# A change to a kernel

A Trainium2 kernel in raw Bass. Each change is traced through the code before it is run; then its result is given, and at the end why.

## The inputs

From the reference program:

~~~python
D_MODEL = 1024
BATCH = 1
SEQ = 256
DEPTH = 2
GRID_W = 64
CTX_LEN = 256
N_BRANCH = 3
BRANCH_W = 1024
Q_BLOCK = 128
EPS = 1e-6
ROPE_BASE = 10000.0
NEG_INF = -1e30
MLA_HEADS = 8
MLA_NOPE = 64
MLA_ROPE = 32
MLA_V = 128
MLA_Q_RANK = 384
MLA_KV_RANK = 256
DIFF_HEADS = 8
DIFF_HD = 64
DIFF_V = 2 * DIFF_HD
SWA_HEADS = 16
SWA_KV_HEADS = 4
SWA_GROUP = SWA_HEADS // SWA_KV_HEADS
SWA_HD = 64
WINDOW = 128
IN_SPLITS = (MLA_Q_RANK, MLA_KV_RANK, MLA_ROPE,
             DIFF_HEADS * 2 * DIFF_HD, DIFF_HEADS * 2 * DIFF_HD, DIFF_HEADS * DIFF_V,
             SWA_HEADS * SWA_HD, SWA_KV_HEADS * SWA_HD, SWA_KV_HEADS * SWA_HD,
             N_BRANCH * BRANCH_W, N_BRANCH * D_MODEL)
D_IN = sum(IN_SPLITS)
DEPTH_2 = 4
N_MIXERS = 3
CHUNK = 128
A_WIDTH = 2 * D_MODEL
A_GROUPS = 8
A_GROUP_DIM = A_WIDTH // A_GROUPS
HEAD_DIM = 128
B_HEADS = D_MODEL // HEAD_DIM
B_PATTERNS = ((128, 1), (512, 4), (2048, 16))
N_B_GROUPS = len(B_PATTERNS)
B_WIDTH = B_HEADS * HEAD_DIM
def setup_inputs(seed=0):
    out = dict(first_inputs(seed))
    for name, value in second_inputs(seed + 1).items():
        if name != "x":
            out[name + "_2"] = value
    return out
def setup_inputs(seed=0):
    import zlib
    import numpy as np
    out = dict(_drawn_inputs(seed))
    spreads = {}
    factors = {'b_mod': 3.304,
     'norm_g': 3.666,
     'mla_q_norm': 8.0,
     'mla_kv_norm': 8.0,
     'diff_subln': 6.383,
     'swa_sink': 8.0,
     'b_q_gain_2': 5.345,
     'b_k_gain_2': 6.35}
    for name, (base, spread) in spreads.items():
        noise = np.random.default_rng([zlib.crc32(name.encode()), seed]).standard_normal(out[name].shape)
        drawn = base * np.exp(spread * noise) if base else spread * noise
        out[name] = __import__('jax').numpy.asarray(drawn.astype(out[name].dtype))
    for name, factor in factors.items():
        out[name] = (out[name] * factor).astype(out[name].dtype)
    return out
~~~

## The kernel

This version passes the check below. Parts that the changes do not touch are left out, as marked.

~~~python
import math
from contextlib import ExitStack
import concourse.bass as bass
import numpy as np
from concourse import mybir
F32 = mybir.dt.float32
F32R = mybir.dt.float32r
ALU = mybir.AluOpType
ACT = mybir.ActivationFunctionType
AX_X = mybir.AxisListType.X
P = 128
D = 1024
KD = D // P
# ... lines 14 to 21 left out
SH, SG, SD = 16, 4, 64
OFF_QC, OFF_KV, OFF_DQ, OFF_DK, OFF_DV = 0, 384, 672, 1696, 2720
OFF_SQ, OFF_SKV, OFF_Z, OFF_GM = 3744, 4768, 5280, 8352
# ... lines 25 to 29 left out
PART_SLOTS = 4
KT = 2
# ... lines 32 to 35 left out
PT_SLOTS = {0: 3, 1: 3, 2: 4}
# ... lines 37 to 63 left out
    def up(self, name, key=None):
        self.count[name] = self.count.get(name, 0) + 1
        self.seen[name, key] = (name, self.count[name])
        return self.sem(name), 1
# ... lines 68 to 71 left out
    def at(self, name, key=None):
        if not self.known:
            return self.sem(name), 1
        other, value = self.known[name, key]
        if other == "emptied":
            return self.emptied(value)
        return self.sem(other), value
# ... lines 79 to 90 left out
    def empties(self, key):
        return self.sem(f"bank{self.bank(key)[0]}_emptied"), 1
class Unit:
    def __init__(self, kind, key, tiles, left, src, rows, col, width, **more):
        self.kind, self.key, self.tiles, self.left, self.width = kind, key, tiles, left, width
        kt = rows // P
        self.chunks = [(src, k, min(KT, kt - k), col, width) for k in range(0, kt, KT)]
        self.kt = kt
        self.more = more
        self.at = []
        self.riders = []
        self.pfirst = self.plast = None
def plan():
# ... lines 104 to 106 left out
    def gemm(*args, **more):
        return place(Unit(*args, **more))
    riding = [(sums, m) for sums in (modulation_unit(*lj) for lj in SUMMED) for m in range(D // (P * KT))]
    def place(u):
        u.pfirst = len(to_split)
        for n, chunk in enumerate(u.chunks):
            u.at.append(len(chunks))
            if u.kind != "mod":
                to_split.append(len(chunks))
            chunks.append(chunk)
            if u.key in CARRIERS and n % 2:
                sums, m = riding.pop(0)
                sums.at.append(len(chunks))
                u.riders.append((n, sums, m))
                chunks.append(sums.chunks[m])
        u.plast = len(to_split) - 1
        steps.append(("gemm", u, None))
        if u.riders and u.riders[-1][2] == len(u.riders[-1][1].chunks) - 1:
            steps.append(("modulation",) + u.riders[-1][1].key[1:])
        return u
# ... lines 127 to 131 left out
    for l in (0, 1):
        qt = ALL_TILES if l == 0 else LAT_TILES
        w_in = ("w_in", l)
# ... lines 135 to 170 left out
        gemm("z", ("z", l, 0, 0), qt, ("h", l), w_in, D, OFF_Z, 512, j=0, l=l, r=0, head=(l, 0, qt))
        with_turn(pend.pop(0))
        def finish(r):
            if r:
                gemm("z", ("z", l, r, 0), qt, ("h", l), w_in, D, OFF_Z + D * r, 512, j=0, l=l, r=r, tail=(l, r, qt))
            gemm("z", ("z", l, r, 1), qt, ("h", l), w_in, D, OFF_Z + D * r + 512, 512, j=1, l=l, r=r,
                 tail=None if r else (l, r, qt))
            for j in range(2):
                if r == 2 and j == 1:
# ... lines 180 to 192 stand in the diff
        for name, col, tiles in (("dq", OFF_DQ, qt), ("dk", OFF_DK, ALL_TILES)):
            for j in range(2):
                pend.append(gemm("rope", (name, l, j), tiles, ("h", l), w_in, D, col + 512 * j, 512, j=j, name=name))
                if len(pend) > 1:
                    with_turn(pend.pop(0))
        for j in range(2):
            if j:
                steps.append(("attend_first", l, 1, qt))
            gemm("value", ("dv", l, j), ALL_TILES, ("h", l), w_in, D, OFF_DV + 512 * j, 512, j=j,
# ... lines 202 to 300 left out
VALUE = {0: MV, 1: 2 * DHD, 2: SD}
# ... lines 302 to 311 left out
def program(nc, dram, out, known):
    ctx = ExitStack()
    with ctx:
        S = Signals(nc, ctx, known)
# ... lines 316 to 318 left out
        def place(name, shape, dt=F32, at=None):
            size = 4 * int(np.prod(shape[1:]))
            where = top[0] if at is None else at
            if at is None:
                top[0] += (size + 31) // 32 * 32
            return nc.alloc_sbuf_tensor_at(name, shape, dt, offset=where)
        X_AT = top[0]
        X = place("x", [P, 4, D])
        H_AT = top[0]
        HH = place("h_high", [P, KD, 512], F32R)
        HL = place("h_low", [P, KD, 512], F32R)
        RAW = place("w_raw", [P, RAW_SLOTS, KT, 512])
        WH_AT = top[0]
        WH = place("w_high_part", [P, PART_SLOTS, KT, 512], F32R)
        WL = place("w_low_part", [P, PART_SLOTS, KT, 512], F32R)
# ... lines 334 to 336 left out
        MODROW = PTS[:, 1024:1280]
        RT = place("rope_tmp", [P, 512])
        R = top[0]
        K16 = 16384
# ... lines 341 to 349 left out
        KL_Y = place("k_low_by_y", [P, 4, 512], F32R, at=R + 3 * K16)
        KL_ACC = place("k_low_by_acc", [P, 4, 512], F32R, at=R + 4 * K16)
        KL_K = place("k_low_by_k", [P, 4, 512], F32R, at=R + K16 + K16 // 2)
        V = place("v", [P, 4, D], at=R + 2 * K16)
        WINDOW = V[:, 0:2, 256:768]
        PTS_V = V[:, 2, 256:768]
# ... lines 356 to 361 stand in the diff
        CH = place("c_high", [P, 5, 512], F32R, at=R + 3 * K16)
# ... lines 363 to 368 stand in the diff
        SUMS_V = place("mod_sums_by_v", [P, 2, 512], at=R + 2 * K16 + 3 * K16 // 4)
        AH = place("acc_high", [P, KD, 512], F32R, at=H_AT + K16)
        AL = place("acc_low", [P, KD, 512], F32R, at=R + 3 * K16)
        JUNK4 = place("update_junk", [P, 4, D], at=R)
        JUNK = place("squares_junk", [P, 2, D], at=R)
        U = place("a_u", [P, 2, 2048], at=R)
        VV = place("a_v", [P, 2, 2048], at=R + K16)
        WIDEH = place("wide_high", [P, 16, 256], F32R, at=R + 2 * K16)
# ... lines 377 to 379 left out
        WST = place("a_ws_turned", [P, 8, P], at=R + 4 * K16 + 12288)
        QTB = place("b_q_turned", [P, NBG, BH, 256], at=R)
        KTB = place("b_k_turned", [P, NBG, BH, 256], at=R + 24576)
# ... lines 383 to 387 left out
        XC = place("c_x", [P, 2, 2048], at=R)
        YC = place("c_y", [P, 2, 2048], at=R + K16)
        MT = place("c_pool_matrix", [P, 4, 384], at=R + 4 * K16)
        IDENT = place("ident", [P, P])
# ... lines 392 to 399 left out
        COND = place("cond", [P, KD, 2])
# ... lines 401 to 423 left out
        banks = [ctx.enter_context(nc.psum_tensor(f"bank{b}", [P, 512], F32)) for b in range(8)]
# ... lines 425 to 433 left out
        def turned_at(r, n):
            slot = n % PT_SLOTS[r]
# ... lines 436 to 479 left out
        def left_high_low(left, k, t):
# ... lines 481 to 489 left out
            if left[0] == "pool":
                return WIDEH[:, 4 * left[1] + k, c:c + P], WIDEL[:, 4 * left[1] + k, c:c + P]
            s = slice(P * t, P * t + P)
            if left[0] == "c":
                return CH[:, k, s], CL[:, k, s]
            if left[0] == "ckv":
                return CH[:, 3 + k, s], CL[:, 3 + k, s]
# ... lines 497 to 502 stand in the diff
            if left[0] == "h" and left[1] < 2:
                return S.at("spare_read", ("turn", "h", left[1], k))
            if left[0] == "h":
                return S.emptied(("turn", "h2", left[1] - 2, k // 2))
            if left[0] == "c":
                return S.emptied(("turn", "c", left[1], k))
            if left[0] == "ckv":
# ... lines 510 to 515 stand in the diff
                return S.emptied(("turn", "by", k // 2))
            if left[0] == "wide":
                return S.emptied(("turn", "wide", left[1], k // 2))
            return S.emptied(("turn", "pool", 2 * left[1] + k // 2))
        def gate(l, s, j):
            if l:
# ... lines 522 to 546 left out
        acc_spill = nc.dram_tensor("acc_spill", [P, 4 * D], F32, kind="Internal").ap()
        block = ctx.enter_context(nc.Block())
        @block.sync
        def _(sp):
            def rows(name, src, at, count, which):
                sp.dma_start(ROWS[at:at + count, which, :], src).then_inc(S.sem("cond_landed"), 16)
            def weights(c):
# ... lines 554 to 557 left out
                _, _, kt, _, width = chunks[c]
                raw, (landed, _) = landing(c)
                sp.dma_start(raw[:, 0:kt, 0:width], chunk_src(c)).then_inc(landed, 16)
# ... lines 561 to 574 left out
        def _(pool):
            nc.gpsimd.memset(ONES[:, :], 1.0).then_inc(*S.up("ones"))
            def load(dst, src, name):
                pool.dma_start(dst, src).then_inc(S.sem(name), 16)
            def rows(name, src, at, count, which):
                load(ROWS[at:at + count, which, :], src, "rows_landed")
            def mix_maps(l, qt):
# ... lines 582 to 587 left out
                for n, (t, h) in enumerate(todo):
# ... lines 589 to 593 left out
                    nc.gpsimd.tensor_tensor(p0, p0, p1, ALU.add).then_inc(*S.up("maps_mixed", (l, t, h)))
                    S.same("probs", (l, 1, t, h), "maps_mixed")
            def sliding(l, qt):
                for t in qt:
                    for g in range(2):
# ... lines 599 to 603 left out
                        nc.gpsimd.tensor_tensor(ES[:, t % 2, hs], SINK[:, l, hs], NM[:, first:first + 8, 0],
                                                ALU.add).then_inc(*S.up("sink_moved", (l, t, g)))
# ... lines 606 to 625 left out
            for n in range(2):
                load(CSH[:, n, :, :], dram["k_rope_hd"][n].rearrange("(t p) f -> p t f", p=P), "tables_landed")
                load(CSB[:, n, :, :], dram["k_rope_b"][n].rearrange("(t p) f -> p t f", p=P), "tables_landed")
            for l in range(2):
                for n, name in enumerate(("diff_lq1", "diff_lk1", "diff_lq2", "diff_lk2")):
                    load(LAMV[:, l, n, :], dram[name][l:l + 1, :].to_broadcast([P, 64]), "small_landed")
                load(SINK[:, l, :], dram["swa_sink"][l:l + 1, :].to_broadcast([P, SH]), "small_landed")
# ... lines 633 to 644 stand in the diff
                pool.wait_ge(*S.filled(("s", 0, 2, ALL_TILES[-1], h, 0)))
            for t in ALL_TILES:
                x = dram["ctx"] if t in CTX_TILES else dram["x"]
                load(X[:, t, :], x[0, P * (t % 2):P * (t % 2) + P, :], f"x{t}_back")
            mix_maps(1, LAT_TILES)
            load_window(1, LAT_TILES)
# ... lines 651 to 662 left out
            pool.wait_ge(*S.filled(("turn", "acc", 1, KD - 1)))
# ... lines 664 to 677 left out
        def _(pe):
# ... lines 679 to 694 left out
            def once(event):
                sem, value = event
                if (str(sem), value) not in waited:
                    waited.add((str(sem), value))
# ... lines 699 to 702 left out
            def gemm(u, turned):
# ... lines 704 to 718 left out
                for n, (src, k0, kt, col, width) in enumerate(u.chunks):
# ... lines 720 to 733 left out
                    if u.more.get("tail") and n == 3 and u.more["r"] == 2:
                        turn_out(u.more["l"], u.more["tail"][2][-1], 1)
                    c = u.at[n]
                    pe.wait_ge(*S.at("w_low", c))
                    slot = part_of[c] % PART_SLOTS
                    for t in u.tiles:
                        if n == 0:
                            open_banks[t] = take("wide", (u.key, t))
                        b = open_banks[t]
# ... lines 743 to 750 stand in the diff
                            mm = pe.matmul(o, low, wh, start=False, stop=(k == u.kt - 1))
                        if n == len(u.chunks) - 1:
                            mm.then_inc(*fills(b))
                            if t == u.tiles[-1]:
                                S.same("w_used", c, f"bank{b}_filled")
                        elif t == u.tiles[-1]:
                            mm.then_inc(*S.up("w_used", c))
                if turned and not turns_inside(u):
                    turn_qk(turned)
            def ride(u, n, pool="out"):
# ... lines 761 to 770 left out
                for kk in range(KT):
                    for half in range(2):
                        a = 32 * (2 * kk + half)
                        mm = pe.matmul(banks[b][a:a + 2, 0:256], COND[:, k0 + kk, :],
                                       raw[:, kk, 256 * half:256 * half + 256], start=(n == 0), stop=last)
                if last:
                    mm.then_inc(*fills(b))
                    S.same("w_used", c, f"bank{b}_filled")
                else:
                    mm.then_inc(*S.up("w_used", c))
            def turn(key, parts, pool="turn", after=()):
# ... lines 782 to 784 left out
                for src, col in parts:
                    p, m = src.shape
                    mm = pe.transpose(banks[b][0:m, col:col + p], src, IDENT[0:p, 0:p])
                mm.then_inc(*fills(b))
# ... lines 789 to 808 left out
            def sum_up(l, j):
# ... lines 810 to 812 left out
                for f in range(4):
                    for s in summed_sides(l, j):
                        mm = pe.matmul(banks[b][:, 2 * f + s:2 * f + s + 1], mod_sums(l, j)[:, s, P * f:P * f + P],
                                       ONES[:, 0:1], start=True, stop=True)
                mm.then_inc(*fills(b))
            def select(l, j, pool):
# ... lines 819 to 821 left out
                for f in range(4):
                    mm = pe.matmul(banks[b][:, 2 * f:2 * f + 2], MODROW[0:98, P * (f % 2):P * (f % 2) + P],
                                   SEL[0:98, f // 2, :], start=True, stop=True)
                mm.then_inc(*fills(b))
# ... lines 826 to 846 left out
            def turn_qk(u):
                width, pieces = qk_parts(u)
# ... lines 849 to 864 left out
            def attend(l, r, qt, start=FIRST, stop=None):
                todo = items(l, r, qt)
                width = VALUE[r]
                for i in range(start, stop or len(todo)):
# ... lines 869 to 902 left out
                    if r < 2 and i >= PV_LAG:
# ... lines 904 to 914 left out
                        for n, kt in enumerate(kts):
                            mm = pe.matmul(banks[open_bank][:, width * gn:width * gn + width],
                                           pt[:, P * n:P * n + P], V[:, kt, vcol:vcol + width],
                                           start=(n == 0), stop=(n == len(kts) - 1))
                        if gn == GROUP[r] - 1:
                            mm.then_inc(*fills(open_bank))
                            S.same("pt_used", (l, r, n_item), f"bank{open_bank}_filled")
                        else:
                            mm.then_inc(*S.up("pt_used", (l, r, n_item)))
            def pair_values(l, todo, n):
# ... lines 925 to 934 left out
                for k, kt in enumerate(kts):
                    for m in range(2):
                        mm = pe.matmul(banks[b][64 * m:64 * m + 64, cols], V[:, kt, vcol:vcol + SD],
                                       turned_at(2, n + m)[:, P * k:P * k + P],
                                       start=(k == 0), stop=(k == len(kts) - 1))
                if h % 8 == 6:
                    mm.then_inc(*fills(b))
                    for m in range(2):
                        S.same("pt_used", (l, 2, n + m), f"bank{b}_filled")
                else:
                    mm.then_inc(*S.up("pt_used", (l, 2, n)))
# ... lines 946 to 951 left out
            def head_norm(l, qt):
                pass
            def turn_y(l, r, qt):
                for half in range(2):
                    turn_late(1 + half, [(("turn", "y", l, r, k), [(Y[:, t, P * k:P * k + P], P * t) for t in qt],
# ... lines 957 to 962 stand in the diff
            def gates(l, kinds):
                for s in kinds:
                    for j in range(2):
                        pe.wait_ge(*S.at("diag", (l, s, j)))
                        once(S.at("ones"))
                        b = take("out", ("gate", l, s, j))
                        n = 2 * s + j
                        pe.matmul(banks[b][:, :], ONES[:, :], stage(n), start=True, stop=True).then_inc(*fills(b))
# ... lines 971 to 982 left out
            def a_mix(i, j):
# ... lines 984 to 987 left out
                for t in LAT_TILES:
                    for g in range(0, 8, 2):
                        b = take("turn4", ("mix", i, t, g))
                        for q in range(2):
                            mm = pe.matmul(banks[b][:, 256 * q:256 * q + 256], WST[:, g + q, :],
                                           VV[:, t - 2, 256 * (g + q):256 * (g + q) + 256], start=True, stop=True)
                        mm.then_inc(*fills(b))
# ... lines 995 to 1006 left out
            def b_scores(i, t, h):
# ... lines 1008 to 1010 left out
                for g in range(NBG):
                    if g == 2 and t == 3:
                        mm.then_inc(*fills(b))
                        b = take(pool, ("bs", t, h, 1))
                    o = banks[b][:, nk * g:nk * g + nk] if not (g == 2 and t == 3) else banks[b][:, 0:nk]
                    mm = pe.matmul(o, QTB[:, g, h, P * (t - 2):P * (t - 2) + P], KTB[:, g, h, 0:nk],
                                   start=True, stop=True)
                mm.then_inc(*fills(b))
# ... lines 1019 to 1025 left out
            def b_attend():
                todo = [(t, h) for t in LAT_TILES for h in range(BH)]
                open_bank = None
                for i in range(FIRST, len(todo) + B_LAG + 1):
# ... lines 1030 to 1039 left out
                    if i > B_LAG:
# ... lines 1041 to 1052 left out
                        for q in range(3 * n):
                            mm = pe.matmul(banks[open_bank][:, P * (h % 4):P * (h % 4) + P], pt[:, P * q:P * q + P],
                                           VB[:, q // n, q % n, P * h:P * h + P],
                                           start=(q == 0), stop=(q == 3 * n - 1))
                        if h % 4 == 3:
                            mm.then_inc(*fills(open_bank))
                            S.same("b_pt_used", n_item, f"bank{open_bank}_filled")
                        else:
                            mm.then_inc(*S.up("b_pt_used", n_item))
# ... lines 1062 to 1068 left out
            def c_pool(q):
# ... lines 1070 to 1072 left out
                for h in range(2):
                    b = take("turn4", ("turn", "pool", 2 * q + h))
                    for n in range(2):
# ... lines 1076 to 1079 left out
                        mm = pe.matmul(o[:, P:256], XC[:, 1, c:c + P], MT[:, q, 256:384], start=False, stop=True)
                    mm.then_inc(*fills(b))
# ... lines 1082 to 1095 left out
        def _(act):
# ... lines 1097 to 1106 left out
            def link(ins):
                ins.then_inc(*S.up("scalar_step"))
                act.wait_ge(*S.nth("scalar_step", S.count["scalar_step"]))
            def prepare(upto):
                while prepared[0] < min(upto, len(to_split)):
                    n = prepared[0]
                    c = to_split[n]
                    _, _, kt, _, width = chunks[c]
# ... lines 1115 to 1117 left out
                    nc.scalar.activation(WH[:, n % PART_SLOTS, 0:kt, 0:width], raw[:, 0:kt, 0:width],
                                         ACT.Copy).then_inc(*S.up("w_high", c))
# ... lines 1120 to 1126 left out
            def gemm(u, turned):
                if turned and turns_inside(u):
                    prepare(u.plast + PART_SLOTS - 1)
                    turn_qk(turned)
                    turned = None
                if u.kind == "mod":
                    if u.key[2] == 3:
                        prepare(1)
                    take_modulation(u.key)
                    if u.key[2] == 3:
                        prepare(2)
                    return
                prepare(u.plast + PART_SLOTS)
                for n, t in enumerate(u.tiles):
                    take_out(u, t)
                    if turned:
                        turn_piece(turned, n)
                if turned:
                    for n in range(len(u.tiles), len(turned.tiles)):
                        turn_piece(turned, n)
                if u.key in before_norm:
                    prepare(u.plast + PART_SLOTS + 1)
                if u.key[0] == "z" and u.key[2:] == (0, 0):
                    load_table(ACT.Exp)
# ... lines 1151 to 1156 left out
            def x_scale(u, t):
                if u.left[0] != "h" or u.left[1] < 2:
                    return {}
                if ("rstd", u.left[1]) not in known_rstd:
                    known_rstd.add(("rstd", u.left[1]))
                    act.wait_ge(*S.at("rstd", u.left[1]))
                return {"scale": RSTD[:, t - 2:t - 1]}
            def take_out(u, t):
                w = u.width
                for key in ((u.key, t),):
# ... lines 1167 to 1214 left out
                    elif u.kind == "value":
                        j = u.more["j"]
                        nc.scalar.copy(V[:, t, 512 * j:512 * j + w], src[:, 0:w]).then_inc(*S.empties(key))
                    elif u.kind == "z" and u.key[2:] == (0, 0):
                        nc.scalar.activation(ACC[:, t, 0:512], src[:, :],
                                             ACT.Sigmoid).then_inc(*S.up("z_sigmoid", key))
                    elif u.kind in ("z", "a_z"):
# ... lines 1222 to 1230 stand in the diff
                                             **x_scale(u, t)).then_inc(*S.up("a_v_out", key))
                        nc.scalar.activation(take_spare(), src[:, :], ACT.Square,
                                             accum_out=STAT[:, 0, 4 * (t - 2) + j:4 * (t - 2) + j + 1], **x_scale(u, t)
                                             ).then_inc(*S.empties(key))
                    elif u.kind == "a_u":
                        j = u.more["j"]
# ... lines 1237 to 1252 left out
                    elif u.kind == "b_z":
                        j = u.more["j"]
                        nc.scalar.activation(YB[:, t - 2, 512 * j:512 * j + 512], src[:, :],
                                             ACT.Sigmoid, **x_scale(u, t)).then_inc(*S.up("b_sigmoid", key))
# ... lines 1257 to 1260 left out
                    elif u.kind == "c_z":
                        j = u.more["j"]
                        nc.scalar.activation(YC[:, t - 2, 512 * j:512 * j + 512], src[:, :],
                                             ACT.Sigmoid, **x_scale(u, t)).then_inc(*S.up("c_sigmoid", key))
# ... lines 1265 to 1268 left out
            def condition():
# ... lines 1270 to 1272 left out
                nc.scalar.activation(SIGC[:, :, :], src, ACT.Sigmoid).then_inc(*S.empties("cond"))
# ... lines 1274 to 1305 left out
            def turn_h(l, half):
                for k in range(KD) if half else ():
# ... lines 1308 to 1319 left out
                    nc.scalar.activation(HH[:, k, :], dst, ACT.Copy).then_inc(*S.up("turned_high", key))
            def split_h(which):
                for k in which:
# ... lines 1323 to 1326 left out
                    if k % 4 != 2:
# ... lines 1328 to 1333 left out
                        if k % 4 == 0:
                            last.then_inc(*S.up("turned_high", key))
# ... lines 1336 to 1338 left out
                    nc.scalar.activation(HH[:, k, :], dst, ACT.Copy).then_inc(*S.up("turned_high", key))
                    if k > 4:
                        prepare(k - 3)
            def high(key, dst, src, scale=None):
# ... lines 1343 to 1347 left out
                ins.then_inc(*S.up("turned_high", key))
# ... lines 1349 to 1383 left out
            def turn_piece(u, n):
                width, pieces = qk_parts(u)
                for t in u.tiles[n:n + 1]:
# ... lines 1387 to 1397 left out
                    nc.scalar.activation(hi, src, ACT.Copy, scale=scale or 1.0).then_inc(*S.up("turned_high", key))
# ... lines 1399 to 1466 left out
            def turn_y(l, r, qt):
                a = P * qt[0]
                for k in range(KD):
                    if k == 4:
                        prepare(by_key[("gm", l, r, 1)].pfirst + 1 + PART_SLOTS)
                    key = ("turn", "y", l, r, k)
                    col = VEC["subln"] + l
                    high(key, YH[:, k, a:512], ps(key)[:, a:512], scale=VCOL[:, col:col + 1] if r == 1 else None)
            def turn_acc(l, qt, half):
                if half == 0:
                    prepare(by_key[("t", l, 2, 1)].pfirst + 1 + PART_SLOTS)
# ... lines 1478 to 1483 stand in the diff
                for i in range(FIRST):
                    b_exponential(i, LAT_TILES[0], i)
            def b_exponential(i, t, h):
                nk = NBG * P * (t - 1)
                pr = STG[:, 768 * (i % 4):768 * (i % 4) + nk]
# ... lines 1489 to 1515 left out
            def turn_wide(i, q):
                for h in range(2):
                    k = 4 * q + 2 * h
                    key = ("turn", "wide", i, k // 2)
                    if i == 2:
# ... lines 1521 to 1525 left out
                        last.then_inc(*S.up("turned_high", key))
# ... lines 1527 to 1574 left out
        def _(dve):
# ... lines 1576 to 1581 left out
            def link(ins):
                ins.then_inc(*S.up("vector_step"))
                dve.wait_ge(*S.nth("vector_step", S.count["vector_step"]))
            def prepare(upto):
                while prepared[0] < min(upto, len(to_split)):
                    c = to_split[prepared[0]]
                    _, _, kt, _, width = chunks[c]
# ... lines 1589 to 1593 left out
                    v.tensor_tensor(WL[:, s, 0:kt, 0:width], raw[:, 0:kt, 0:width],
                                    WH[:, s, 0:kt, 0:width].bitcast(F32), ALU.subtract).then_inc(*S.up("w_low", c))
# ... lines 1596 to 1598 left out
            def add_modulation(c, sums, m):
# ... lines 1600 to 1610 left out
                for kk in range(KT):
                    k = KT * m + kk
                    for s in sides:
# ... lines 1614 to 1616 left out
                        else:
                            dve.wait_ge(*S.at("mod_step", (l, j, s, k - 1)))
                            ins = v.scalar_tensor_tensor(out=part, in0=raw[:, kk, :], scalar=scale, in1=part,
# ... lines 1620 to 1624 left out
            def low(key, dst, src, hi, scale=None):
                dve.wait_ge(*S.at("turned_high", key))
                if scale is None:
                    ins = v.tensor_tensor(dst, src, hi.bitcast(F32), ALU.subtract)
                else:
                    ins = v.scalar_tensor_tensor(out=dst, in0=src, scalar=scale, in1=hi.bitcast(F32),
                                                 op0=ALU.mult, op1=ALU.subtract)
                ins.then_inc(*S.empties(key))
            def rope(dst, src, n, width, cos, sin, after_last_read=None):
# ... lines 1634 to 1640 left out
                ins = v.tensor_tensor(dst, src, cosb, ALU.mult)
# ... lines 1642 to 1647 left out
            def gemm(u, turned):
                if turned and turns_inside(u):
                    prepare(u.plast + PART_SLOTS - 1)
                    turn_qk(turned)
                    turned = None
                if u.kind == "mod":
                    return
                prepare(u.plast + PART_SLOTS)
                for n, t in enumerate(u.tiles):
                    take_out(u, t)
                    if turned:
                        turn_piece(turned, n)
                if turned:
                    for n in range(len(u.tiles), len(turned.tiles)):
                        turn_piece(turned, n)
                if u.key in before_norm:
                    prepare(u.plast + PART_SLOTS + 1)
            def take_out(u, t):
                for key in ((u.key, t),):
# ... lines 1667 to 1691 left out
                    elif kind == "z" and u.key[2:] == (0, 0):
                        dve.wait_ge(*S.at("z_sigmoid", key))
                        v.tensor_tensor(ACC[:, t, cols], ACC[:, t, cols], src[:, :], ALU.mult).then_inc(*S.empties(key))
                        dve.wait_ge(*S.emptied(key))
                    elif kind in ("z", "a_z"):
# ... lines 1697 to 1699 left out
                        if kind == "z":
                            ins = v.tensor_tensor(sg, sg, src[:, :], ALU.mult)
                        else:
                            ins = v.scalar_tensor_tensor(out=sg, in0=src[:, :], scalar=RSTD[:, t - 2:t - 1], in1=sg,
# ... lines 1704 to 1712 left out
                        if kind == "z" and u.more["r"] == 1:
                            for q in range(4):
                                f, h = slice(P * q, P * q + P), 8 * t + 4 * j + q
                                ins = v.scalar_tensor_tensor(out=y[:, f], in0=y[:, f], scalar=STAT[:, 2, h:h + 1],
                                                             in1=sg[:, f], op0=ALU.mult, op1=ALU.mult)
                        else:
                            ins = v.tensor_tensor(y, y, sg, ALU.mult)
                        ins.then_inc(*S.up("spare_read", key))
                        S.same(name, k2, "spare_read")
                    elif kind == "branch":
# ... lines 1723 to 1737 stand in the diff
                        s = 0 if t in CTX_TILES else 1
                        dve.wait_ge(*S.filled(key))
                        dve.wait_ge(*S.emptied(("gate", l, s, j)))
                        if l == 0:
                            dve.wait_ge(S.sem(f"x{t}_back"), 16)
                        v.tensor_tensor(halves(RT[:, :]), halves(src[:, :]), gate(l, s, j),
# ... lines 1744 to 1749 left out
                    elif kind == "add":
                        dve.wait_ge(*S.filled(key))
                        v.tensor_tensor(X[:, t, cols], X[:, t, cols], src[:, :], ALU.add).then_inc(*S.empties(key))
# ... lines 1753 to 1758 left out
                    elif kind == "b_qk":
                        n = stage_no[key]
                        which, g = u.more["which"], u.more["g"]
                        slot = n % 4
# ... lines 1763 to 1765 left out
                        v.tensor_scalar(BST[:, slot, 1, :], BST[:, slot, 0, :], 1.0 / P, EPS, ALU.mult,
                                        ALU.add).then_inc(*S.up("b_variance", key))
# ... lines 1768 to 1789 left out
            def rope_in_place(x, n, width, cos, sin, key):
# ... lines 1791 to 1799 left out
                v.tensor_tensor(x, turned, scaled, ALU.add).then_inc(*S.up("staged", key))
# ... lines 1801 to 1808 left out
            def condition():
# ... lines 1810 to 1813 left out
                for half in range(2):
                    ins = v.tensor_tensor(SEL[:, half, :], IDENT[:, 32 * half:32 * half + 2],
# ... lines 1816 to 1820 left out
            def small():
# ... lines 1822 to 1824 left out
                v.tensor_reduce(LAMS[:, :, :], LAMP[:, :, :, :], AX_X, ALU.add).then_inc(*S.up("lam_sums"))
# ... lines 1826 to 1834 left out
            def modulation(l, j):
# ... lines 1836 to 1843 left out
                v.tensor_tensor(cols[:, :, sides], ps(key)[:, 0:8].rearrange("p (f s) -> p f s", s=2)[:, :, sides],
                                bias[:, :, sides], ALU.add).then_inc(*S.empties(key))
                dve.wait_ge(*S.emptied(key))
                modulated.add((l, j))
                for half in range(2) if l == 0 else ():
                    if j == half + 2:
                        a = VEC["norm_g"] + 4 * half
                        g = VCOL[:, a:a + 4].unsqueeze(2).to_broadcast([P, 4, 2])
                        v.scalar_tensor_tensor(out=HA[:, 0, 4 * half:4 * half + 4, :],
                                               in0=MODV[:, 0, KD + 4 * half:KD + 4 * half + 4, :], scalar=1.0, in1=g,
                                               op0=ALU.add, op1=ALU.mult).then_inc(*S.up("h_affine", (0, half)))
# ... lines 1855 to 1869 left out
            def norm(l, tiles):
# ... lines 1871 to 1877 left out
                else:
                    if l == 2:
                        ins = v.tensor_tensor(RSTD[:, :], RSTD[:, :], STAT[:, 2, 2:4], ALU.mult)
# ... lines 1881 to 1934 left out
            def turn_h2(i, half):
                if not half:
                    prepare(by_key[last_unit[i]].pfirst + 2 + PART_SLOTS)
                for k in (4 * half, 4 * half + 2):
                    key = ("turn", "h2", i, k // 2)
                    dve.wait_ge(*S.at("turned_high", key))
                    for q in range(2):
                        col = VEC["gain2"] + KD * i + k + q
                        ins = v.scalar_tensor_tensor(out=HL[:, k + q, 0:256], in0=ps(key)[:, 256 * q:256 * q + 256],
# ... lines 1944 to 1980 left out
            def turn_piece(u, n):
# ... lines 1982 to 1996 left out
                if u.kind in ("rope", "swa_k"):
                    for t in u.tiles[n:n + 1]:
                        key = ("turn", u.key, t)
                        hi, lo, scale = parted(u, t)
                        if u.key[0] == "dq" and u.key[1] == 0:
                            dve.wait_ge(S.sem("acc_saved"), 16)
# ... lines 2003 to 2063 left out
            def outputs(l, r, t, g):
# ... lines 2065 to 2080 left out
                if (r, g) == (0, 0):
                    for h in range(n):
                        f = slice(w * h, w * h + w)
                        ins = v.scalar_tensor_tensor(out=Y[:, t, f], in0=src[:, h, :], scalar=RL[:, t % 2, 0, h:h + 1],
# ... lines 2085 to 2099 left out
            def head_norm(l, qt):
                a = 8 * qt[0]
                v.tensor_scalar(STAT[:, 1, a:32], STAT[:, 0, a:32], 1.0 / P, EPS, ALU.mult,
                                ALU.add).then_inc(*S.up("head_variance", l))
# ... lines 2104 to 2106 left out
            def turn_y(l, r, qt):
                a = P * qt[0]
                for k in range(KD):
                    if k == 4:
                        prepare(by_key[("gm", l, r, 1)].pfirst + 1 + PART_SLOTS)
                    key = ("turn", "y", l, r, k)
                    col = VEC["subln"] + l
                    low(key, YL[:, k, a:512], ps(key)[:, a:512], YH[:, k, a:512],
                        scale=VCOL[:, col:col + 1] if r == 1 else None)
            def turn_acc(l, qt, half):
                if half == 0:
                    prepare(by_key[("t", l, 2, 1)].pfirst + 1 + PART_SLOTS)
# ... lines 2119 to 2124 stand in the diff
            def gate_diagonals(l, kinds):
                for s in kinds:
                    for j in range(2):
                        st = stage(2 * s + j)
                        for q in range(4):
                            f = 2 * KD + 4 * j + q
# ... lines 2131 to 2151 left out
            def a_norm(i):
                link(v.tensor_reduce(STAT[:, 2, 0:2], STAT[:, 0, 0:8].rearrange("p (t q) -> p t q", t=2), AX_X, ALU.add))
                v.tensor_scalar(STAT[:, 1, 0:2], STAT[:, 2, 0:2], 1.0 / 2048, EPS, ALU.mult,
                                ALU.add).then_inc(*S.up("a_variance", i))
# ... lines 2156 to 2161 left out
            def a_mix(i, j):
                for t in LAT_TILES:
                    for g in range(0, 8, 2):
# ... lines 2165 to 2167 left out
                        for q in range(2):
                            col = VEC2["b_s"] + 8 * j + g + q
                            u = U[:, t - 2, 256 * (g + q):256 * (g + q) + 256]
                            ins = v.scalar_tensor_tensor(out=u, in0=ps(key)[:, 256 * q:256 * q + 256],
# ... lines 2172 to 2174 left out
            def turn_wide(i, q):
                for h in range(2):
                    k = 4 * q + 2 * h
                    key = ("turn", "wide", i, k // 2)
                    if i == 2:
                        dve.wait_ge(*S.at("turned_high", key))
                        for n in range(2):
                            col = VEC2["c_scale"] + k + n
                            ins = v.scalar_tensor_tensor(out=WIDEL[:, k + n, :], in0=ps(key)[:, 256 * n:256 * n + 256],
# ... lines 2184 to 2210 left out
            def b_attend():
                todo = [(t, h) for t in LAT_TILES for h in range(BH)]
                for i in range(FIRST, len(todo) + B_LAG + 3):
# ... lines 2214 to 2221 left out
                    if i >= B_LAG + 3 and todo[i - B_LAG - 3][1] % 4 == 3:
# ... lines 2223 to 2233 left out
                        v.tensor_tensor(y, y, RT[:, :], ALU.mult).then_inc(*S.up("b_y", (t, g)))
# ... lines 2235 to 2311 left out
~~~

## The check

Each version is built for the chip and then run in the instruction-level simulator with its race detector on. The run must end, and the outputs must be finite and agree with the reference within bounds. A version can fail by a data race, a semaphore race, a deadlock, NaN or inf, wrong values, a read of memory that it has not written, or a refusal by the build. The simulator fills memory that was never written with NaN and refuses most reads of bytes that still belong to an earlier tile.

## Change 1, to the kernel above

~~~diff
--- before.py
+++ after.py
@@ -180,13 +180,15 @@
                     steps.append(("gate_diagonals", l, (0, 1) if l == 0 else (1,)))
                 if j == 1:
                     steps.append(("turn_y", l, r, qt))
-                gemm("gm", ("gm", l, r, j), qt, ("h", l), w_in, D, OFF_GM + D * r + 512 * j, 512, j=j)
+                gemm("gm", ("gm", l, r, j), qt, ("h", l), w_in, D, OFF_GM + D * r + 512 * j, 512, j=j,
+                     across=l == 0)
             if r == 2:
                 steps.append(("gates", l, (0, 1) if l == 0 else (1,)))
             for j in range(2):
                 if r == 2 and j == 1:
                     steps.append(("turn_acc", l, qt, 0))
-                gemm("branch", ("t", l, r, j), qt, ("y", l, r), ("w_branch", l, r), D, 512 * j, 512, j=j, r=r, l=l)
+                gemm("branch", ("t", l, r, j), qt, ("y", l, r), ("w_branch", l, r), D, 512 * j, 512, j=j, r=r, l=l,
+                     across=l == 0)
         steps.append(("attend", l, 0, qt))
         finish(0)
         pend = []
@@ -356,6 +358,7 @@
         OUT_V = V[:, 3, 256:768]
         Y = place("y", [P, 4, D], at=R + 3 * K16)
         ACC = place("acc", [P, 4, D], at=R + 4 * K16)
+        ACC_T = place("acc_turned", [P, KD, 512], at=R + 4 * K16)
         YH = place("y_high", [P, KD, 512], F32R, at=R)
         YL = place("y_low", [P, KD, 512], F32R, at=R + K16)
         MC = place("mla_c", [P, 4, QR + KVR + ROT], at=R + 3 * K16 + 20480)
@@ -363,6 +366,7 @@
         CL = place("c_low", [P, 5, 512], F32R, at=R + 3 * K16 + 10240)
         XN = place("x_normed", [P, 4, D], at=R + 3 * K16)
         G = place("g", [P, 4, D], at=R + 2 * K16)
+        G_T = place("g_turned", [P, KD, 512], at=R + 2 * K16)
         GATE = place("gate", [P, 2, D], at=H_AT)
         GATE_LAT = place("gate_lat", [P, KD, 512], at=H_AT)
         SUMS_X = place("mod_sums_by_x", [P, 2, 512], at=X_AT)
@@ -497,6 +501,13 @@
             if left[0] == "acc":
                 return AH[:, k, s], AL[:, k, s]
             return YH[:, k, s], YL[:, k, s]
+        def left_all(left, k):
+            return (HH[:, k, :], HL[:, k, :]) if left[0] == "h" else (YH[:, k, :], YL[:, k, :])
+        def gated_sum(u, t):
+            j = u.more["j"]
+            if u.more["across"]:
+                return ACC_T[:, 4 * j + t, :], G_T[:, 4 * j + t, :]
+            return ACC[:, t, 512 * j:512 * j + 512], G[:, t, 512 * j:512 * j + 512]
         def left_ready(left, k):
             if left[0] == "cond":
                 return S.at("cond")
@@ -510,6 +521,8 @@
                 return S.emptied(("turn", "c", left[1], 3 + k))
             if left[0] == "y":
                 return S.emptied(("turn", "y", left[1], left[2], k))
+            if left[0] == "acc" and left[1] == 0:
+                return S.at("acc_split", k)
             if left[0] == "acc":
                 return S.emptied(("turn", "acc", left[1], k))
             if left[0] == "by":
@@ -633,12 +646,12 @@
             for t in ALL_TILES:
                 for j in range(2):
                     pool.wait_ge(*S.emptied((("t", 0, 0, j), t)))
-            load(acc_spill, ACC[:, :, :].rearrange("p t d -> p (t d)"), "acc_saved")
+            load(acc_spill, ACC_T[:, :, :].rearrange("p k n -> p (k n)"), "acc_saved")
             mix_maps(0, ALL_TILES)
             for m in range(2):
                 pool.wait_ge(*S.filled(("s", 0, 1, ALL_TILES[-1], DH - 1, m)))
             pool.wait_ge(S.sem("acc_saved"), 16)
-            load(ACC[:, :, :].rearrange("p t d -> p (t d)"), acc_spill, "acc_back")
+            load(ACC_T[:, :, :].rearrange("p k n -> p (k n)"), acc_spill, "acc_back")
             load_window(0, ALL_TILES)
             sliding(0, ALL_TILES)
             for h in (SH - 2, SH - 1):
@@ -743,8 +756,16 @@
                         for kk in range(kt):
                             k = k0 + kk
                             once(left_ready(u.left, k))
+                            o = banks[b][:, 0:width]
+                            if u.more.get("across"):
+                                high, low = left_all(u.left, k)
+                                block = slice(P * t, P * t + P)
+                                wh, wl = WH[:, slot, kk, block], WL[:, slot, kk, block]
+                                pe.matmul(o, wh, high, start=(k == 0), stop=False)
+                                pe.matmul(o, wh, low, start=False, stop=False)
+                                mm = pe.matmul(o, wl, high, start=False, stop=(k == u.kt - 1))
+                                continue
                             high, low = left_high_low(u.left, k, t)
-                            o = banks[b][:, 0:width]
                             wh, wl = WH[:, slot, kk, 0:width], WL[:, slot, kk, 0:width]
                             pe.matmul(o, high, wh, start=(k == 0), stop=False)
                             pe.matmul(o, high, wl, start=False, stop=False)
@@ -957,6 +978,8 @@
                                           "turn4", [("y_gated", (l, r, t, half)) for t in qt])
                                          for k in range(4 * half, 4 * half + 4)])
             def turn_acc(l, qt, half):
+                if l == 0:
+                    return
                 turn_late(1 if half else 2, [(("turn", "acc", l, k), [(ACC[:, t, P * k:P * k + P], P * t) for t in qt],
                                               "turn4", [("acc_summed", (l, 2, t, half)) for t in qt])
                                              for k in range(4 * half, 4 * half + 4)])
@@ -1222,9 +1245,7 @@
                         nc.scalar.activation(take_spare(), src[:, :], ACT.Sigmoid,
                                              **x_scale(u, t)).then_inc(*S.up("spare_written", key))
                     elif u.kind == "gm":
-                        j = u.more["j"]
-                        nc.scalar.activation(G[:, t, 512 * j:512 * j + 512], src[:, :],
-                                             ACT.Sigmoid).then_inc(*S.empties(key))
+                        nc.scalar.activation(gated_sum(u, t)[1], src[:, :], ACT.Sigmoid).then_inc(*S.empties(key))
                     elif u.kind == "a_v":
                         j = u.more["j"]
                         nc.scalar.activation(VV[:, t - 2, 512 * j:512 * j + 512], src[:, :], ACT.Identity,
@@ -1478,6 +1499,10 @@
                 a = P * qt[0]
                 for k in range(4 * half, 4 * half + 4):
                     key = ("turn", "acc", l, k)
+                    if l == 0:
+                        act.wait_ge(*S.at("acc_summed", (0, 2, k % 4, half)))
+                        nc.scalar.activation(AH[:, k, :], ACC_T[:, k, :], ACT.Copy).then_inc(*S.up("turned_high", key))
+                        continue
                     high(key, AH[:, k, a:512], ps(key)[:, a:512])
             def b_first():
                 load_table(ACT.Exp)
@@ -1723,15 +1748,16 @@
                         l, r = u.more["l"], u.more["r"]
                         dve.wait_ge(*S.filled(key))
                         dve.wait_ge(*S.emptied((("gm", l, r, j), t)))
+                        total, g = gated_sum(u, t)
                         if r == 0:
-                            v.tensor_tensor(ACC[:, t, cols], src[:, :], G[:, t, cols], ALU.mult).then_inc(*S.empties(key))
+                            v.tensor_tensor(total, src[:, :], g, ALU.mult).then_inc(*S.empties(key))
                             dve.wait_ge(*S.emptied(key))
                         else:
-                            v.tensor_tensor(RT[:, :], src[:, :], G[:, t, cols], ALU.mult).then_inc(*S.empties(key))
+                            v.tensor_tensor(RT[:, :], src[:, :], g, ALU.mult).then_inc(*S.empties(key))
                             dve.wait_ge(*S.emptied(key))
                             if l == 0 and r == 1:
                                 dve.wait_ge(S.sem("acc_back"), 16)
-                            link(v.tensor_tensor(ACC[:, t, cols], ACC[:, t, cols], RT[:, :], ALU.add))
+                            link(v.tensor_tensor(total, total, RT[:, :], ALU.add))
                             S.same("acc_summed", (l, r, t, j), "vector_step")
                     elif kind == "update":
                         l = u.more["l"]
@@ -2119,6 +2145,11 @@
                 a = P * qt[0]
                 for k in range(4 * half, 4 * half + 4):
                     key = ("turn", "acc", l, k)
+                    if l == 0:
+                        dve.wait_ge(*S.at("turned_high", key))
+                        v.tensor_tensor(AL[:, k, :], ACC_T[:, k, :], AH[:, k, :].bitcast(F32),
+                                        ALU.subtract).then_inc(*S.up("acc_split", k))
+                        continue
                     low(key, AL[:, k, a:512], ps(key)[:, a:512], AH[:, k, a:512])
             def gates(l, kinds):
                 pass
~~~

### Trace

1. Hunks in order.
- Plan: `gm` and `branch` units get `across=l == 0`.
- `ACC_T` [P,8,512] sits on the offset of `ACC`, and `G_T` on that of `G`. Each is 16384 bytes per partition, like its twin.
- New helpers `left_all` and `gated_sum`; `left_ready` for `("acc",0)` becomes `S.at("acc_split", k)`.
- Pool: spill and restore are spelled through `ACC_T`.
- PE gemm: in `across`, a block of weights is stationary and all tokens move. PE `turn_acc` returns at once for l = 0.
- Act: `gm` writes through `gated_sum`; `turn_acc` for l = 0 copies `ACC_T` to `AH`.
- DVE: `branch` works through `gated_sum`; `turn_acc` for l = 0 subtracts into `AL` and increments `acc_split`.

2. Shapes and legality. `wh = WH[:, slot, kk, block]` is [128,128] and `high = HH[:, k, :]` is [128,512]. A matmul gives `lhsT.T @ rhs`, so the bank receives [128 features, 512 tokens], the whole of `banks[b][:, 0:512]`. That fills one 2 KiB bank, which the Trainium skill's PSUM page gives as the limit. Both operands are F32R, as before the change, with roles swapped. The group opens with `start=(k == 0)` on its first matmul; at k = 7 the third matmul has `stop`. `mm` is set before `continue`, so `fills(b)` and `w_used` still attach to the last matmul. The local `block` shadows the `nc.Block()` name only inside PE `gemm`.

3. Index run. Chunk columns start at 512*j, and block t adds 128*t.
- j=0, t=0: features 0..127, slot 4*0+0 = 0.
- j=0, t=3: features 384..511, slot 3.
- j=1, t=2: features 768..895, slot 6.
- j=1, t=3: features 896..1023, slot 7.

So `ACC_T[p, k, token]` is feature 128k+p, which is the layout that `AH[:, k, s]` needs. For l = 0, `qt` is `ALL_TILES`, used as four tiles, so four blocks cover 512 columns. `gm` and `branch` use the same slot formula, so gate and product match. Products are hi·hi, hi·lo and lo·hi as before.

4. Is every token of the left operand written when PE starts k? The old code made the same `left_ready(u.left, k)` wait before tile 0 and then read all tiles of that k with no further wait. For y, `turn_y` with a = 0 fills `YH[:, k, 0:512]` in one go, and `emptied(("turn","y",...))` comes from the `low` instruction after it. Closed.

5. Spill. Pool waits on `emptied` of t(0,0,j) for both j and every t, so all eight slots are final before the DMA. Flattening [p,k,n] covers the same 16 KiB, and the restore uses the same map. DVE waits `acc_back` >= 16 at r = 1 before it reads `total`. Closed.

6. `ACC` as scratch: `z` (0,0,0) leaves its gate in `ACC[:, t, 0:512]`, bytes 4096t to 4096t+2047. The first `ACC_T` write, t(0,0,0), block 1, takes bytes 2048..4095, and block 2 takes 4096..6143, the gate of tile 1. Could that gate still be needed? The branch matmul needs `YH`, which needs the turned y, whose transposes wait on `y_gated` for every tile. DVE then waits `filled(key)`. Every gate read is therefore behind it.

7. `G_T` against V. Slot 4j+t sits at byte 2048(4j+t). New j=0 covers rows 0 and 1 of V, j=1 rows 2 and 3. Earlier than before are only row 0 columns 512..1023 (j=0, t=1) and row 1 columns 512..1023 (j=0, t=3). Those rows hold V and part of `WINDOW`. V is read by PE before the gm matmuls; the skill's TensorE page says matmuls start and complete in program order, so `filled` of gm follows those reads. `WINDOW` feeds scores whose probabilities are consumed by those PE matmuls. `OUT_V` and `PTS_V` lie in rows 2 and 3 and are now hit later.

8. The other way: a later write of `V[:, t]` while `G_T` is still read. The wait on it is in a left-out line. If it is per tile on the j=1 branch unit, row 3 needs slots 6 and 7 (t=2,3 of j=1), row 2 needs slots 4 and 5 (t=0,1), and rows 0 and 1 need j=0, all earlier on DVE; DVE also waits `emptied(key)` after each multiply. Any wait that protected the old row t protects the new one. For `SUMS_V`, side 1 at byte 14336 is slot 7, the same unit as old t=3, j=1; side 0 at 12288 moves from (j=0,t=3) to (j=1,t=2). Its lifetime is not printed, so that byte range stays the less certain one.

9. `AH` over `HL`. The transposes that used to stand between are gone, so what orders the overwrite after PE's reads of `HL`? Act waits `acc_summed (0, 2, k % 4, half)`. For k = 0 that is block 0 of t(0,2,0); for k = 5, block 1 of t(0,2,1). It is set after DVE saw that unit `filled`, and PE issues the unit after gm(0,2,0) and gm(0,2,1) and after `gates`. PE completes in order, so `HL` is dead. `AL` over `Y`: turn_y(0,2) fed the same branch unit, so its reads are also complete. The chain goes on through `turned_high` to DVE.

10. `acc_summed` for (0,2,t,half) is exactly slot 4*half+t, and `link` has awaited the add. Act and DVE therefore read final sums. DVE waits `turned_high` before reading `AH`. `acc_split` is incremented eight times by DVE alone, in order k = 0..7, and PE waits for k+1.

11. Next writers of `ACC`, now that act and DVE read it instead of PE: layer 1's z, `MC`, `CL` and `KL_ACC` come from matmuls on h of layer 1. That depends on the layer-0 update, which waits every `acc_split`; DVE's read orders act's as well through `turned_high`. Closed.

12. Deadlock. At half 0, act and DVE call `prepare` up to t(0,2,1).pfirst+5, needing the first chunk of t(0,2,1) used. PE reaches it without any acc event; the banks of t(0,2,0) were emptied in the preceding `take_out`. No bank is taken for `("turn","acc",0,k)`, and no printed line waits on `filled` or `emptied` of such a key: the pool's `filled` is for layer 1. `gated_sum` reads `u.more["across"]`, which every printed gm and branch unit has.

13. Weighing: no fault follows from printed lines. The riskiest new access is act's write of `AH` over `HL`, closed by `act.wait_ge(*S.at("acc_summed", (0, 2, k % 4, half)))`. What remains open is unseen waits around V. The version is expected to pass.

Verdict before the run: it passes the check (chance of passing: 86 in 100).

### Result

The version passed the check. It also gave the right result on a Trainium2 chip.

## Why change 1 passed

A near version read memory that it had not written, or went out of bounds:

~~~text
RuntimeError: Attempt to read data for sbuf tensor acc_72 (id: 29) accessed memory that's potentially conflicting with
  - acc_turned_73 (line 326, 
~~~

From that version to this one:

~~~diff
--- before.py
+++ after.py
@@ -647,10 +647,10 @@
                 for j in range(2):
                     pool.wait_ge(*S.emptied((("t", 0, 0, j), t)))
-            load(acc_spill, ACC[:, :, :].rearrange("p t d -> p (t d)"), "acc_saved")
+            load(acc_spill, ACC_T[:, :, :].rearrange("p k n -> p (k n)"), "acc_saved")
             mix_maps(0, ALL_TILES)
             for m in range(2):
                 pool.wait_ge(*S.filled(("s", 0, 1, ALL_TILES[-1], DH - 1, m)))
             pool.wait_ge(S.sem("acc_saved"), 16)
-            load(ACC[:, :, :].rearrange("p t d -> p (t d)"), acc_spill, "acc_back")
+            load(ACC_T[:, :, :].rearrange("p k n -> p (k n)"), acc_spill, "acc_back")
             load_window(0, ALL_TILES)
             sliding(0, ALL_TILES)
~~~

The easiest place to break is the spill around layer 0's first branch sum. `ACC` and `ACC_T` are both placed at `R + 4 * K16` with 16384 bytes per partition, and through `gated_sum` layer 0's sums are now written under `ACC_T`. The spill therefore has to read that name: `load(acc_spill, ACC_T[:, :, :].rearrange("p k n -> p (k n)"), "acc_saved")`.

The near version's spill read `ACC[:, :, :]`. Its message says a read of `acc_72` touched memory potentially conflicting with `acc_turned_73`. Between the two versions only the spill and the restore differ. The spill is the one that reads the SBUF tensor, so it is the refused access. The deciding rule comes from the message: in the simulator, most reads of bytes last written under one allocated name are refused under an overlapping one.

The restore matters for the same reason. It writes `ACC_T`, the name that the r = 1 addition then reads through `total`. A version with the spill corrected and the restore still through `ACC` was not run.

Order and contents hold too. Pool waits on `emptied` for all eight pairs of unit and tile, both flattenings cover the same 16384 bytes in the same order, and DVE waits for `acc_back` at 16. On those grounds the near version would likely move the same bytes on a chip; not run.

The trace in hindsight. Step 5 closed the spill's waits and byte map but never asked which name owns the bytes, the point where the near version fell; step 13 named `AH` over `HL` riskiest instead.

Step 6, "The first `ACC_T` write, t(0,0,0), block 1", is false: the first is block 0, slot 0, bytes 0..2047, the gate of tile 0. The same waits cover it.

Step 7, "Earlier than before are only row 0 … and row 1", is false: slot 5, row 2 columns 512..1023, moves from (j=1, t=2) to (j=1, t=1). So "now hit later" fails for the half of `PTS_V` in columns 512..767 of row 2 of `V`. It fails for the half of `OUT_V` in columns 512..767 of row 3 too: that is slot 7, written at (j=1, t=3) before and after the change.

Step 8 rested on left-out waits around V. The pass settles that doubt, and the one about `SUMS_V`, for the simulator; the chip result was right as well.

To carry over. When a change writes a buffer through a second name placed at the same offset, check that every later read of those bytes, a DMA spill included, uses the name that last wrote them, and that a restore writes the name read next.
